# A change to a kernel

A Trainium2 kernel in Tile. Each change is traced through the code before it is run; then its result is given, and at the end why.

## The inputs

From the reference program:

~~~python
D_MODEL = 1024
BATCH = 1
SEQ = 256
DEPTH = 1
DEC_BATCH = 1
DEC_SEQ = 2048
PAST_LEN = 128
GRID_W = 64
WIN_ROWS = 8
WIN_COLS = 16
NA_HEADS = 8
NA_HEAD_DIM = D_MODEL // 16
NA_WIDTH = NA_HEADS * NA_HEAD_DIM
F_GROUPS = 8
F_GROUP_DIM = D_MODEL // 16
F_WIDTH = F_GROUPS * F_GROUP_DIM
MIX_WIDTH = NA_WIDTH + F_WIDTH
IN_WIDTH = 4 * NA_WIDTH + 2 * F_WIDTH
Q_BLOCK_COLS = 16
N_COL_BLOCKS = GRID_W // Q_BLOCK_COLS
K_SLAB_COLS = 2 * Q_BLOCK_COLS
RMS_EPS = 1e-6
NEG_INF = -1e30
kernel_name = 'hybrid_na_fourier_encoder'
_drawn_inputs = setup_inputs
def setup_inputs(seed: int = 0) -> dict:
    key = jax.random.key(seed)
    ks = jax.random.split(key, 12)
    f32 = jnp.float32
    nrm = lambda k, shp: jax.random.normal(k, shp, f32)
    return {
        'x_prompt': nrm(ks[0], (BATCH, SEQ, D_MODEL)),
        'x_sample': nrm(ks[1], (DEC_BATCH, DEC_SEQ, D_MODEL)),
        'w_in': nrm(ks[2], (DEPTH, D_MODEL, IN_WIDTH)) * D_MODEL ** -0.5,
        'rpb': nrm(ks[3], (DEPTH, NA_HEADS, 2 * WIN_ROWS - 1, 2 * WIN_COLS - 1)) * 0.5,
        'w_fourier': nrm(ks[4], (DEPTH, F_WIDTH, F_WIDTH)) * F_WIDTH ** -0.5,
        'b_fourier': nrm(ks[5], (DEPTH, F_WIDTH)) * 0.01,
        'g_pre': 1.0 + 0.1 * nrm(ks[6], (DEPTH, D_MODEL)),
        'g_na': 1.0 + 0.1 * nrm(ks[7], (DEPTH, NA_WIDTH)),
        'g_f': 1.0 + 0.1 * nrm(ks[8], (DEPTH, F_WIDTH)),
        'w_out': nrm(ks[9], (DEPTH, MIX_WIDTH, D_MODEL)) * MIX_WIDTH ** -0.5,
        'g_post': 1.0 + 0.1 * nrm(ks[10], (DEPTH, D_MODEL)),
    }
def setup_inputs(seed=0):
    import zlib
    import numpy as np
    out = dict(_drawn_inputs(seed))
    spreads = {}
    factors = {'b_fourier': 7.811}
    for name, (base, spread) in spreads.items():
        noise = np.random.default_rng([zlib.crc32(name.encode()), seed]).standard_normal(out[name].shape)
        drawn = base * np.exp(spread * noise) if base else spread * noise
        out[name] = __import__('jax').numpy.asarray(drawn.astype(out[name].dtype))
    for name, factor in factors.items():
        out[name] = (out[name] * factor).astype(out[name].dtype)
    return out
~~~

## The kernel

This version passes the check below. Parts that the changes do not touch are left out, as marked.

~~~python
from collections import deque
from contextlib import ExitStack
import numpy as np
import concourse.bacc as bacc
import concourse.bass as bass
import concourse.tile as tile
from concourse import mybir
from concourse.bass_utils import run_bass_kernel_spmd
F32 = mybir.dt.float32
F32R = mybir.dt.float32r
I32 = mybir.dt.int32
AF = mybir.ActivationFunctionType
ALU = mybir.AluOpType
PSUM = bass.MemoryType.PSUM
DRAM = bass.MemoryType.DRAM
TP, TS = 256, 2048
T = TP + TS
D = 1024
KC = 8
NA = 512
EPS = 1e-6
# ... lines 22 to 27 stand in the diff
    n1 = np.arange(128)
    f1 = np.zeros((128, 128))
    for k1 in range(64):
        f1[:, 2 * k1] = np.cos(2 * np.pi * ((k1 * n1) % 128) / 128)
        f1[:, 2 * k1 + 1] = np.sin(2 * np.pi * ((k1 * n1) % 128) / 128) if k1 else (-1.0) ** n1
    c["f1"] = f1
    nrm = 1.0 / np.sqrt(2048 * 64)
    n2 = np.arange(16)
    d = np.zeros((128, 16, 128))
    for g in range(16):
        for kl in range(4):
            k1 = 4 * g + kl
            for k2 in range(16):
                if k1:
                    k = k1 + 128 * k2
                elif k2 < 8:
                    k = 128 * k2
                else:
                    k = 64 + 128 * (k2 - 8)
                co = np.cos(2 * np.pi * ((n2 * k) % 2048) / 2048) * nrm
                si = np.sin(2 * np.pi * ((n2 * k) % 2048) / 2048) * nrm
                ca = k2 * 4 + kl
                cb = 64 + ca
                r0 = (kl * 2) * 16 + n2
                r1 = (kl * 2 + 1) * 16 + n2
# ... lines 53 to 73 left out
    for b in range(2):
        s = slice(64 * b, 64 * b + 64)
# ... lines 76 to 79 left out
    for p in range(128):
        cc = 31 - p % 32
        for b in range(2):
            qc = 32 * b + cc
            ws = min(max(qc - 8, 0), 48)
            kc = 24 * b + np.arange(40)
            cm[p, b] = np.where((kc >= ws) & (kc < ws + 16), 0.0, BIG)
# ... lines 87 to 92 left out
    c["rmask"] = rm
    return {k: np.ascontiguousarray(v.astype(np.float32)) for k, v in c.items()}
def layout(inp):
    a = {}
    x = np.concatenate([inp["x_prompt"].reshape(TP, D), inp["x_sample"].reshape(TS, D)], 0)
    a["xn"] = x
    a["xt"] = x.reshape(18, 128, KC, 128).transpose(0, 3, 2, 1)
    w = inp["w_in"][0].reshape(KC, 128, 6, 512)
    q, k, v, za, u, zf = [w[:, :, i] for i in range(6)]
    a["wvu"] = np.stack([m[:, :, h * 256:(h + 1) * 256].reshape(2, 4, 128, 256).transpose(0, 2, 1, 3)
                         for m in (v, u) for h in range(2)])
    a["wz"] = np.stack([m[:, :, h * 128:(h + 1) * 128].transpose(1, 0, 2) for m in (zf, za, k, q) for h in range(4)])
# ... lines 105 to 110 left out
    a["bf"] = inp["b_fourier"][0].reshape(4, 128).T
    a["gpre"] = inp["g_pre"][0].reshape(KC, 128).T
    a["gmix"] = np.concatenate([inp["g_na"][0], inp["g_f"][0]]).reshape(8, 128).T
    a["wo"] = inp["w_out"][0].reshape(2, 4, 128, D)
    a["gpost"] = inp["g_post"][0].reshape(1, D)
    return {k: np.ascontiguousarray(v) for k, v in a.items()}
def pbc(ap, n=128):
    return bass.AP(tensor=ap.tensor, offset=ap.offset, ap=[[0, n]] + [list(d) for d in ap.ap[1:]])
def newton(nc, y, s, t):
    if y.shape[-1] == 1:
        nc.vector.scalar_tensor_tensor(out=t, in0=y, scalar=s, in1=y, op0=ALU.mult, op1=ALU.mult)
    else:
        nc.vector.tensor_tensor(out=t, in0=y, in1=y, op=ALU.mult)
        nc.vector.tensor_tensor(out=t, in0=t, in1=s, op=ALU.mult)
    nc.vector.tensor_scalar(t, t, -0.5, 1.5, ALU.mult, ALU.add)
def rsqrt_act(nc, pool, dst, ssum, n, scale):
    s = pool.tile([128, n], F32, tag="rs", name="rs")
    nc.vector.tensor_scalar(s, ssum, scale, EPS, ALU.mult, ALU.add)
    y = pool.tile([128, n], F32, tag="ry", name="ry")
    nc.scalar.activation(y, s, AF.Sqrt)
    nc.vector.reciprocal(y, y)
    t = pool.tile([128, n], F32, tag="rt", name="rt")
    newton(nc, y, s, t)
    nc.vector.tensor_tensor(out=dst, in0=y, in1=t, op=ALU.mult)
def rsqrt_dve(nc, pool, dst, ssum, n, scale):
    s = pool.tile([128, n], F32, tag="ds", name="ds")
    nc.vector.tensor_scalar(s, ssum, scale, EPS, ALU.mult, ALU.add)
    i = pool.tile([128, n], I32, tag="di", name="di")
    nc.vector.tensor_scalar(i, s.bitcast(I32), 1, None, ALU.logical_shift_right)
    nc.vector.tensor_scalar(i, i, -1, 0x5F3759DF, ALU.mult, ALU.add)
    y = i.bitcast(F32)
    t = pool.tile([128, n], F32, tag="dt", name="dt")
    for k in range(3):
        newton(nc, y, s, t)
        o = dst if k == 2 else pool.tile([128, n], F32, tag="dy%d" % k, name="dy")
        nc.vector.tensor_tensor(out=o, in0=y, in1=t, op=ALU.mult)
        y = o
def mm3(nc, out, lh, ll, rh, rl, first, last):
    nc.tensor.matmul(out, lh, rh, start=first, stop=False)
    nc.tensor.matmul(out, lh, rl, start=False, stop=False)
    nc.tensor.matmul(out, ll, rh, start=False, stop=last)
def build(tc, A, O):
    nc = tc.nc
    es = ExitStack()
    es.enter_context(tc.manual_schedule(engines={mybir.EngineType.PE}))
    cst = es.enter_context(tc.tile_pool(name="cst", bufs=1))
    dr = es.enter_context(tc.tile_pool(name="dr", bufs=1, space=DRAM))
# ... lines 158 to 160 left out
    zD = dr.tile([2, 512, T], F32, name="zD")
# ... lines 162 to 165 left out
    oD = dr.tile([T, D], F32, name="oD")
    yD = dr.tile([2, 4, 128, T], F32, name="yD")
    ident = cst.tile([128, 128], F32, name="ident")
# ... lines 169 to 172 left out
    gmix = cst.tile([128, KC], F32, name="gmix")
# ... lines 174 to 176 left out
    invf = cst.tile([128, 18], F32, name="invf")
    inva = cst.tile([128, 18], F32, name="inva")
    dnyq = cst.tile([128, 2], F32, name="dnyq")
    cm = cst.tile([128, 2, 40], F32, name="cm")
    rmask = cst.tile([128, 11], F32, name="rmask")
# ... lines 182 to 184 left out
    st = ph.enter_context(tc.tile_pool(name="st", bufs=2))
    hp = ph.enter_context(tc.tile_pool(name="hp", bufs=1))
    ps = ph.enter_context(tc.tile_pool(name="psA", bufs=5, space=PSUM))
# ... lines 188 to 196 left out
    def split(raw, shape, g, eng):
        eng.tensor_tensor(out=raw, in0=raw, in1=g.unsqueeze(2).to_broadcast(shape), op=ALU.mult)
        wh = gt(shape, F32R, "wh")
        nc.scalar.copy(wh, raw)
        wl = gt(shape, F32R, "wl")
        nc.vector.tensor_tensor(out=wl, in0=raw, in1=wh.bitcast(F32), op=ALU.subtract)
        return wh, wl
    WS = [128, 4, 256]
# ... lines 205 to 210 left out
    raws = [load(WS, A["wvu"][0, 0], "wr")]
# ... lines 212 to 216 left out
    for j in range(2):
        wh = gt(WS, F32R, "wh")
        wl = gt(WS, F32R, "wl")
        w.append((wh, wl))
    def split0(j):
        wh, wl = w[j]
# ... lines 223 to 228 left out
    def proj_tok(out, cols, w):
        for k in range(KC):
            wh, wl = w[k // 4]
# ... lines 232 to 244 left out
    for c in range(18):
# ... lines 246 to 256 left out
        sq = st.tile([128, 128], F32, tag="sq", name="sq")
# ... lines 258 to 260 left out
        if c == 16:
            raws = load_vu(1)
# ... lines 263 to 283 left out
    raws = load_vu(2)
# ... lines 285 to 294 left out
    for half in range(2):
        w = split_vu(raws, nc.gpsimd)
        if half == 0:
            raws = load_vu(3)
        hs = slice(half * 256, half * 256 + 256)
# ... lines 300 to 322 left out
    for b in range(16):
        kind, blk = divmod(b, 4)
        wh, wl = nw
# ... lines 326 to 328 left out
        for cs in CH:
# ... lines 330 to 342 left out
            if kind < 2:
                nc.scalar.activation(f[:, :n], f[:, :n], AF.Silu)
                nc.sync.dma_start(zD[kind, rows, cs], f[:, :n])
            else:
                dst = kD if kind == 2 else qD
                fh = st.tile([128, 512], F32R, tag="fh", name="fh", bufs=2)
                nc.scalar.copy(fh[:, :n], f[:, :n])
                nc.gpsimd.tensor_tensor(out=f[:, :n].bitcast(F32R), in0=f[:, :n], in1=fh[:, :n].bitcast(F32),
                                        op=ALU.subtract)
                for i, src in enumerate((fh[:, :n].bitcast(F32), f[:, :n])):
                    nc.sync.dma_start(dst[blk, i, :, :, cs].rearrange("d h t -> h d t"), src)
# ... lines 354 to 362 left out
    def load_d(j):
        return load([128, 8, 128], A["d2"][:, 8 * j:8 * j + 8, :], "d2")
    zgs = [load_z(0)]
    d2 = [load_d(0)]
    zgs.append(load_z(1))
    d2.append(load_d(1))
    ph.close()
    kp0 = es.enter_context(tc.tile_pool(name="kp0", bufs=1, side="right"))
    tp = es.enter_context(tc.tile_pool(name="tp", bufs=1, side="right"))
    jl = es.enter_context(tc.tile_pool(name="jl", bufs=3, side="right"))
    pq_ = ExitStack()
    sqp = pq_.enter_context(tc.tile_pool(name="sqp", bufs=1, side="right"))
    sqs = sqp.tile([128, T], F32, name="sqs")
    ab = pf.enter_context(tc.tile_pool(name="ab", bufs=1))
    ps = pf.enter_context(tc.tile_pool(name="psF", bufs=4, space=PSUM))
    pg = ExitStack()
    sm = pg.enter_context(tc.tile_pool(name="smF", bufs=1))
    f256 = sm.tile([128, 2, 258], F32, name="f256")
    nc.sync.dma_start(f256, A["f256"])
    up = sm.tile([128, 2, 512], F32, name="up")
    nc.sync.dma_start(up, uD.rearrange("(t p) c -> p t c", p=128))
    cs2 = sm.tile([128, 2, 128], F32, name="cs2")
    nc.sync.dma_start(cs2, A["cs"])
    wf = sm.tile([128, 4, 512], F32, name="wf")
    nc.sync.dma_start(wf, A["wf"])
    AB = []
    for c in range(4):
        th = ab.tile([128, 2, NCOL], F32R, name=f"abh{c}")
        tl = ab.tile([128, 2, NCOL], F32R, name=f"abl{c}")
        AB.append((th, tl))
    def split_ps(dh, dl, src):
        nc.scalar.copy(dh, src)
        nc.vector.tensor_tensor(out=dl, in0=src, in1=dh.bitcast(F32), op=ALU.subtract)
    def stage2(gq, zg, c):
        th, tl = AB[c]
        p = ps.tile([128, 4, 128], F32, tag="b", name="pab")
# ... lines 399 to 401 left out
        for m in range(2):
            src = p[:, :, m * 64:m * 64 + 64].rearrange("p g (k l) -> p g k l", l=4)
            v = lambda a: a[:, m, :1024].rearrange("p (k q g l) -> p q g k l", k=16, q=4, g=4)[:, gq]
            split_ps(v(th), v(tl), src)
        if gq == 0:
            p = ps.tile([128, 2], F32, tag="a", name="pny")
            nc.tensor.matmul(p, zg[0][:, c * 128:c * 128 + 128], dnyq, start=True, stop=True)
            split_ps(th[:, :, 1024:1025], tl[:, :, 1024:1025], p.unsqueeze(2))
        if gq == 2:
            p = ps.tile([128, 2, 129], F32, tag="a", name="pup")
# ... lines 412 to 416 left out
    def pq(m):
        th, tl = [], []
        for c in range(4):
# ... lines 420 to 422 left out
            p = ps.tile([128, 512], F32, tag="a", name="ppq")
            nc.tensor.matmul(p, cs2[:, m, :], wf[:, c, :], start=True, stop=True)
            split_ps(h[:, c % 2, :], l[:, c % 2, :], p)
            th.append(h[:, c % 2, :])
            tl.append(l[:, c % 2, :])
        PQ.append((th, tl))
    for gq in range(4):
        for c in range(4):
            stage2(gq, zgs[gq], c)
        if gq < 2:
            zgs.append(load_z(gq + 2))
# ... lines 434 to 437 left out
    def load_k(pool, pr, nq=4):
        kk, jobs = [], []
        n = 2 * T // nq
        for i in range(2):
            t = pool.tile([128, 2, T], F32R, tag="k%d" % i, name="kt")
            kk.append(t.rearrange("p h (r c) -> p h r c", c=64))
            for q in range(nq):
                src = kD[pr, i].rearrange("d h t -> d (h t)")[:, q * n:q * n + n]
                src = bass.AP(tensor=src.tensor, offset=src.offset, ap=[[0, 2]] + [list(x) for x in src.ap])
                dst = t.rearrange("p h t -> p (h t)")[:, q * n:q * n + n].bitcast(F32)
                jobs.append((dst, src))
        return kk, jobs
    def load_t(pr):
        tt = tp.tile([128, 2, 2, 480], F32, tag="tt", name="tt")
        jobs = []
        R = A["rp"]
        for b in range(2):
            for rr in range(4):
                src = bass.AP(tensor=R.tensor, offset=R.offset + (rr * 96 + pr * 24) * 79 + (8 if b == 0 else 0),
                              ap=[[1, 32], [79, 24], [1, 40]])
                jobs.append((tt[32 * rr:32 * rr + 32, b].rearrange("p h (i x) -> p (h i) x", x=40), src))
        return tt, jobs
    def mask_t(tt, b, h):
# ... lines 461 to 474 stand in the diff
            t = jl.tile([128, 2, 128], F32, tag="vm", name="vm", bufs=6)
            blk = key % 9
            nc.sync.dma_start(t, vD[:, 4 * blk:4 * blk + 4, :, pr * 128:pr * 128 + 128]
                              .rearrange("b r c e -> (r c) b e"))
            vmain[pr, key] = t
# ... lines 480 to 486 stand in the diff
                g = dict(k0=4, nr=8, t0=4, blks=[1, 2])
            elif rb == 8:
                g = dict(k0=28, nr=8, t0=0, blks=[7 + 9, 8 + 9])
            else:
                g = dict(k0=4 * rb - 4, nr=11, t0=0, blks=[rb - 1, rb, rb + 1])
            g["rb"] = rb
            g["pr"] = pr
            for b in range(2):
                for h in range(2):
                    units.append((g, b, h))
        return units
    def prep(g):
        rb, pr = g["rb"], g["pr"]
        cs = slice(pr * 128, pr * 128 + 128)
        ts = slice(rb * 256, rb * 256 + 256)
        q = jl.tile([128, 2, 256], F32R, tag="q", name="q", bufs=3)
        nc.sync.dma_start(q.bitcast(F32), qD[pr, :, :, :, ts].rearrange("i d h t -> (i d) h t"))
        g["q"] = q
        g["v"] = [get_v(pr, x) for x in g["blks"]]
        ve = jl.tile([88, 2, 128], F32, tag="ve", name="ve", bufs=3)
        for b in range(2):
            c0 = 0 if b == 0 else 24
            nc.sync.dma_start(ve[:8 * g["nr"], b, :], vD[1 - b, g["k0"]:g["k0"] + g["nr"], c0:c0 + 8, cs])
        g["ve"] = ve
        za = jl.tile([128, 256], F32, tag="za", name="za", bufs=3)
        nc.sync.dma_start(za, zD[1, cs, ts])
        g["za"] = za
    U = [units_of(pr) for pr in range(4)]
    knext, jobs = load_k(kp0, 0, 2)
# ... lines 516 to 527 stand in the diff
    sm = pg.enter_context(tc.tile_pool(name="smY", bufs=2))
    m0 = sm.tile([128, 1], F32, name="m0", bufs=1)
    for e in range(4):
        Y = sm.tile([128, T], F32, tag="Y", name="Y", bufs=1)
        for ti in range(3):
            n = 386 if ti == 2 else 384
            cs = slice(384 * ti, 384 * ti + n)
            p1 = ps.tile([128, 512], F32, tag="a", name="py1")
            p2 = ps.tile([128, 512], F32, tag="b", name="py2")
            es_ = slice(e * 128, e * 128 + 128)
            for m, p in ((0, p1), (1, p2)):
                for c in range(4):
                    mm3(nc, p[:, :n], PQ[m][0][c][:, es_], PQ[m][1][c][:, es_],
                        AB[c][0][:, m, cs], AB[c][1][:, m, cs], c == 0, c == 3)
            t1 = sm.tile([128, 386], F32, tag="t1", name="t1", bufs=3)
            nc.scalar.activation(t1[:, :n], p1[:, :n], AF.Identity, bias=bfs[:, e:e + 1])
            if e == 0 and ti == 0:
                nc.scalar.activation(m0, t1[:, 0:1], AF.Exp, scale=0.0)
            def comb(out, sl, op, view=None):
                a, b = t1[:, sl], p2[:, sl]
                if view is not None:
                    a, b = view(a), view(b)
                nc.vector.tensor_tensor(out=out, in0=a, in1=b, op=op)
            nk = 4 if ti == 2 else 6
            k20 = 6 * ti
            v3 = lambda a: a.rearrange("p (k l) -> p k l", l=64)
            l0 = 1 if ti else 0
            Y3 = Y[:, TP:].rearrange("p (k l) -> p k l", l=128)
            comb(Y3[:, k20:k20 + nk, l0:64], slice(0, nk * 64), ALU.subtract, lambda a: v3(a)[:, :, l0:64])
            kend = 15 - k20 - nk
            comb(Y3[:, 15 - k20:kend if kend >= 0 else None:-1, 127:64:-1], slice(0, nk * 64), ALU.add,
# ... lines 559 to 561 left out
            if ti == 0:
                comb(Yt[:, 30:20:-2, 0:1], slice(64, 384), ALU.add, col)
            elif ti == 1:
                comb(Yt[:, 12:16:2, 0:1], slice(0, 128), ALU.subtract, col)
                comb(Yt[:, 20:16:-2, 0:1], slice(0, 128), ALU.add, col)
                comb(Yt[:, 1:9:2, 0:1], slice(128, 384), ALU.subtract, col)
                comb(Yt[:, 31:23:-2, 0:1], slice(128, 384), ALU.add, col)
            else:
                comb(Yt[:, 9:17:2, 0:1], slice(0, 256), ALU.subtract, col)
                comb(Yt[:, 23:15:-2, 0:1], slice(0, 256), ALU.add, col)
                comb(Y[:, TP + 1024:TP + 1025], slice(256, 257), ALU.subtract)
                comb(Y[:, 0:129], slice(257, 386), ALU.subtract)
                comb(Y[:, 255:128:-1], slice(258, 385), ALU.add)
        nc.sync.dma_start(yD[1, e], Y)
        for i in range(3):
            ts = slice(i * 768, i * 768 + 768)
            if e == 0:
                nc.scalar.activation(sqs[:, ts], Y[:, ts], AF.Square)
            else:
                sq = sm.tile([128, 768], F32, tag="sqf", name="sqf", bufs=2)
                nc.scalar.activation(sq, Y[:, ts], AF.Square)
# ... lines 583 to 595 stand in the diff
        p = ps.tile([128, 512], F32, tag="po", name="pr", bufs=2)
        nc.tensor.matmul(p[:1, :n], ones, sqs[:, js], start=True, stop=True)
        nc.scalar.copy(sqs[:1, js], p[:1, :n])
        if j == 4:
# ... lines 600 to 672 stand in the diff
            nc.sync.dma_start(oD[t * 128:t * 128 + 128, :], o)
        else:
            nc.vector.tensor_scalar(o[:, ns], p, invf[:, t:t + 1], None, ALU.mult)
    def a_norm(rb):
        p = ps.tile([128, 128], F32, tag="pv", name="pna")
# ... lines 678 to 845 stand in the diff
    arrays = {**layout({k: np.asarray(v) for k, v in inputs.items()}), **constants()}
    nc = bacc.Bacc("TRN2", target_bir_lowering=False, num_devices=1)
    A = {k: nc.dram_tensor(k, v.shape, mybir.dt.from_np(v.dtype), kind="ExternalInput").ap()
         for k, v in arrays.items()}
    O = {"yo": nc.dram_tensor("yo", (T, D), F32, kind="ExternalOutput").ap()}
    with tile.TileContext(nc) as tc:
        build(tc, A, O)
    r = run_bass_kernel_spmd(nc, [arrays], core_ids=[0])
    y = np.asarray(r.results[0]["yo"])
    return y[:TP].reshape(1, TP, D), y[TP:].reshape(1, TS, D)
~~~

## The check

Each version is built for the chip and then run in the instruction-level simulator with its race detector on. The run must end, and the outputs must be finite and agree with the reference within bounds. A version can fail by a data race, a semaphore race, a deadlock, NaN or inf, wrong values, a read of memory that it has not written, or a refusal by the build. The simulator fills memory that was never written with NaN and refuses most reads of bytes that still belong to an earlier tile. Tile gives a tile its slot at its first write; tiles of one tag take their slots in the order in which the code first writes them, while other ready work may be reordered; a deadlock over slots is found when the kernel is built.

## Change 1, to the kernel above

~~~diff
--- before.py
+++ after.py
@@ -22,6 +22,12 @@
 BIG = 1e30
 NCOL = 1154
 NG = 9
+ORDER = [0, 1, 8, 2, 3, 4, 5, 6, 7]
+LAG = 2
+FS = 9
+FN = 4
+YB = 3
+MAN = {mybir.EngineType.Activation, mybir.EngineType.DVE, mybir.EngineType.Pool}
 def constants():
     c = {}
     c["ident"] = np.eye(128, dtype=np.float32)
@@ -461,14 +467,10 @@
         v = tt[:, b, h].rearrange("p (i x) -> p i x", x=40)
         nc.gpsimd.tensor_tensor(out=v, in0=cm[:, b].unsqueeze(1).to_broadcast([128, 12, 40]), in1=v,
                                 op=ALU.subtract)
-    def mask_i(tt):
-        ti = tp.tile([128, 2, 2, 440], F32, tag="ti", name="ti")
-        for b in range(2):
-            for h in range(2):
-                nc.gpsimd.tensor_tensor(out=ti[:, b, h].rearrange("p (i x) -> p i x", x=40),
-                                        in0=tt[:, b, h, :440].rearrange("p (i x) -> p i x", x=40),
-                                        in1=rmask.unsqueeze(2).to_broadcast([128, 11, 40]), op=ALU.add)
-        return ti
+    def mask_i(ti, tt, b, h):
+        nc.gpsimd.tensor_tensor(out=ti[:, b, h].rearrange("p (i x) -> p i x", x=40),
+                                in0=tt[:, b, h, :440].rearrange("p (i x) -> p i x", x=40),
+                                in1=rmask.unsqueeze(2).to_broadcast([128, 11, 40]), op=ALU.add)
     vmain = {}
     def get_v(pr, key):
         if (pr, key) not in vmain:
@@ -480,7 +482,7 @@
         return vmain[pr, key]
     def units_of(pr):
         units = []
-        for rb in [0, 1, 8, 2, 3, 4, 5, 6, 7]:
+        for rb in ORDER:
             if rb == 0:
                 g = dict(k0=0, nr=4, t0=4, blks=[0])
             elif rb == 1:
@@ -516,12 +518,13 @@
     for d, x in jobs:
         nc.sync.dma_start(d, x)
     ttn, jobs = load_t(0)
+    tin = tp.tile([128, 2, 2, 440], F32, tag="ti", name="ti")
     for d, x in jobs:
         nc.sync.dma_start(d, x)
     for b in range(2):
         for h in range(2):
             mask_t(ttn, b, h)
-    tin = mask_i(ttn)
+            mask_i(tin, ttn, b, h)
     prep(U[0][0][0])
     prep(U[0][4][0])
     pg = ExitStack()
@@ -583,13 +586,16 @@
                 (nc.gpsimd if e < 3 else nc.vector).tensor_tensor(out=sqs[:, ts], in0=sqs[:, ts], in1=sq, op=ALU.add)
     pg.close()
     pf.close()
+    ET = mybir.EngineType
+    es.enter_context(tc.manual_schedule(engines=MAN))
     pt = ExitStack()
     jp = pt.enter_context(tc.tile_pool(name="jp", bufs=2))
     sm = pt.enter_context(tc.tile_pool(name="smA", bufs=2))
     ps = pt.enter_context(tc.tile_pool(name="psT", bufs=1, space=PSUM))
     ptb = [ps.tile([128, 512], F32, name=f"ptb{i}") for i in range(2)]
-    ysq = None
-    gpb = None
+    ysq = sm.tile([128, T], F32, name="ysq", bufs=1)
+    wo1 = sm.tile([128, 2, 4, D], F32R, name="wo1", bufs=1)
+    gpb = sm.tile([128, D], F32, name="gpb", bufs=1)
     def f_norm(j):
         js = slice(512 * j, min(T, 512 * j + 512))
         n = js.stop - js.start
@@ -600,73 +606,55 @@
             nc.sync.dma_start(sD, sqs[:1, :])
             ss = sm.tile([128, 18], F32, tag="ss", name="ss", bufs=1)
             nc.sync.dma_start(ss, sD.rearrange("o (t p) -> p (o t)", p=128))
-            rsqrt_dve(nc, sm, invf, ss, 18, 1.0 / 512)
-    def load_wo(half):
-        r = []
-        for c in range(4):
-            raw = sm.tile([128, D], F32, tag="of", name="wor")
-            nc.sync.dma_start(raw, A["wo"][half, c])
-            g = gmix[:, half * 4 + c:half * 4 + c + 1]
-            wh = sm.tile([128, D], F32R, tag="wo", name="woh", bufs=8)
-            nc.scalar.activation(wh, raw, AF.Copy, scale=g)
-            wl = sm.tile([128, D], F32R, tag="wo", name="wol", bufs=8)
-            nc.vector.scalar_tensor_tensor(out=wl, in0=raw, scalar=g, in1=wh.bitcast(F32), op0=ALU.mult,
-                                           op1=ALU.subtract)
-            r.append((wh, wl))
-        return r
+            return ss
+    def wo_load(half, c):
+        raw = sm.tile([128, D], F32, tag="of", name="wor")
+        nc.sync.dma_start(raw, A["wo"][half, c])
+        return raw
+    def wo_split(half, c, raw, wh, wl):
+        g = gmix[:, half * 4 + c:half * 4 + c + 1]
+        nc.scalar.activation(wh[:, c], raw, AF.Copy, scale=g)
+        nc.vector.scalar_tensor_tensor(out=wl[:, c], in0=raw, scalar=g, in1=wh[:, c].bitcast(F32), op0=ALU.mult,
+                                       op1=ALU.subtract)
+    tiles = [{"t": t, "half": 1} for t in range(18)]
+    tiles += [{"t": 2 * rb + j, "half": 0} for rb in ORDER for j in range(2)]
+    for a, b in zip(tiles, tiles[1:]):
+        a["next"] = b
     def ys_load(d):
         t, half = d["t"], d["half"]
         ts = slice(t * 128, t * 128 + 128)
         n = 4 if half else 3
-        raw = sm.tile([128, 4, 128], F32, tag="yr", name="yr")
-        nc.sync.dma_start(raw[:, :n], yD[half, :n, :, ts].rearrange("c p t -> p c t"))
+        d["raw"] = sm.tile([128, 4, 128], F32, tag="yr", name="yr")
+        nc.sync.dma_start(d["raw"][:, :n], yD[half, :n, :, ts].rearrange("c p t -> p c t"))
         if half:
-            z = sm.tile([128, 4, 128], F32, tag="yz", name="yz", bufs=1)
-            nc.sync.dma_start(z, zD[0, :, ts].rearrange("(c p) t -> p c t", p=128))
-            nc.gpsimd.tensor_tensor(out=raw, in0=raw, in1=z, op=ALU.mult)
-        d["raw"] = raw
+            d["z"] = sm.tile([128, 4, 128], F32, tag="yz", name="yz", bufs=1)
+            nc.sync.dma_start(d["z"], zD[0, :, ts].rearrange("(c p) t -> p c t", p=128))
+    def ys_mul(d):
+        if d["half"]:
+            nc.gpsimd.tensor_tensor(out=d["raw"], in0=d["raw"], in1=d["z"], op=ALU.mult)
     def ys_split(d):
-        t, n = d["t"], 4 if d["half"] else 3
-        raw = d["raw"]
+        n = 4 if d["half"] else 3
         h = sm.tile([128, 4, 128], F32R, tag="yh", name="yh")
         l = sm.tile([128, 4, 128], F32R, tag="yl", name="yl")
-        parts = [(slice(0, n), raw[:, :n])]
-        if n == 3:
-            parts.append((3, d["last"][:, (t % 2) * 128:(t % 2) * 128 + 128]))
-        for i, src in parts:
-            nc.scalar.copy(h[:, i], src)
-            nc.vector.tensor_tensor(out=l[:, i], in0=src, in1=h[:, i].bitcast(F32), op=ALU.subtract)
-        d["hl"] = (h, l)
-    fq = deque()
-    def run_piece():
-        fn, n, d = fq.popleft()
-        if "raw" not in d:
-            ys_load(d)
-        if "hl" not in d:
-            ys_split(d)
-        fn(d, n)
-        if fq:
-            e = fq[0][2]
-            if e is d and len(fq) > 1:
-                e = fq[1][2]
-            if e is not d:
-                if "raw" not in e:
-                    ys_load(e)
-                elif "hl" not in e:
-                    ys_split(e)
-    def out_half(hl, wo, n):
-        h, l = hl
-        ns = slice(n * 512, n * 512 + 512)
-        p = ps.tile([128, 512], F32, tag="po", name="po", bufs=2)
-        for c in range(4):
-            mm3(nc, p, h[:, c], l[:, c], wo[c][0][:, ns], wo[c][1][:, ns], c == 0, c == 3)
-        return p
-    def f_piece(state, n):
-        t = state["t"]
+        d["h"], d["l"] = h, l
+        nc.scalar.copy(h[:, :n], d["raw"][:, :n])
+        nc.vector.tensor_tensor(out=l[:, :n], in0=d["raw"][:, :n], in1=h[:, :n].bitcast(F32), op=ALU.subtract)
+    def ys_last(d):
+        h, l, src = d["h"], d["l"], d["last"]
+        nc.scalar.copy(h[:, 3], src)
+        nc.vector.tensor_tensor(out=l[:, 3], in0=src, in1=h[:, 3].bitcast(F32), op=ALU.subtract)
+    def ox_load(d):
+        t = d["t"]
+        tr = slice(t * 128, t * 128 + 128)
+        d["of"] = sm.tile([128, D], F32, tag="of", name="of2")
+        nc.sync.dma_start(d["of"], oD[tr, :])
+        d["xt"] = sm.tile([128, D], F32, tag="xt", name="xt")
+        nc.sync.dma_start(d["xt"], A["xn"][tr, :])
+    def f_evac(d, n, p):
+        t = d["t"]
         if n == 0:
-            state["o"] = sm.tile([128, D], F32, tag="xt", name="ofs")
-        p = out_half(state["hl"], wo, n)
-        o = state["o"]
+            d["o"] = sm.tile([128, D], F32, tag="xt", name="ofs")
+        o = d["o"]
         ns = slice(n * 512, n * 512 + 512)
         if n:
             nc.scalar.activation(o[:, ns], p, AF.Copy, scale=invf[:, t:t + 1])
@@ -678,168 +666,263 @@
         for j in range(2):
             t = 2 * rb + j
             nc.tensor.matmul(p[:, j:j + 1], ysq[:, t * 128:t * 128 + 128], ones, start=True, stop=True)
-        rsqrt_dve(nc, sm, inva[:, 2 * rb:2 * rb + 2], p[:, :2], 2, 1.0 / 512)
-    def a_piece(state, n):
-        t = state["t"]
+        rsq_ops(inva[:, 2 * rb:2 * rb + 2], p[:, :2], 2, 1.0 / 512, None)
+    def a_evac(d, n, p):
+        t = d["t"]
         tr = slice(t * 128, t * 128 + 128)
         if n == 0:
-            if t % 2 == 0:
-                a_norm(t // 2)
-            of = sm.tile([128, D], F32, tag="of", name="of2")
-            nc.sync.dma_start(of, oD[tr, :])
-            xt = sm.tile([128, D], F32, tag="xt", name="xt")
-            nc.sync.dma_start(xt, A["xn"][tr, :])
-            state["of"], state["xt"] = of, xt
-            state["sa"] = sm.tile([128, 4], F32, tag="sa", name="sa")
-        p = out_half(state["hl"], wo, n)
-        of, xt, sa = state["of"], state["xt"], state["sa"]
+            d["sa"] = sm.tile([128, 4], F32, tag="sa", name="sa")
+        of, xt, sa = d["of"], d["xt"], d["sa"]
         ns = slice(n * 512, n * 512 + 512)
         nc.vector.scalar_tensor_tensor(out=of[:, ns], in0=p, scalar=inva[:, t:t + 1], in1=of[:, ns],
                                        op0=ALU.mult, op1=ALU.add)
         jk = sm.tile([128, 512], F32, tag="jk", name="jk", bufs=1)
         nc.scalar.activation(jk, of[:, ns], AF.Square, accum_out=sa[:, n:n + 1])
         nc.gpsimd.tensor_tensor(out=of[:, ns], in0=of[:, ns], in1=gpb[:, ns], op=ALU.mult)
-        if n:
-            nc.vector.tensor_tensor(out=sa[:, 2:3], in0=sa[:, 0:1], in1=sa[:, 1:2], op=ALU.add)
-            rsqrt_dve(nc, sm, sa[:, 3:4], sa[:, 2:3], 1, 1.0 / D)
-            for ns in (slice(0, 512), slice(512, 1024)):
-                nc.vector.scalar_tensor_tensor(out=xt[:, ns], in0=of[:, ns], scalar=sa[:, 3:4], in1=xt[:, ns],
-                                               op0=ALU.mult, op1=ALU.add)
-                nc.sync.dma_start(O["yo"][tr, ns], xt[:, ns])
-    for t in range(18):
-        s = {"t": t, "half": 1}
-        for n in range(2):
-            fq.append((f_piece, n, s))
-    for pr in range(4):
-        kk, tt = knext, ttn
-        units = U[pr]
-        def scores(g, b, h):
-            n = g["nr"] * 40
-            kh, kl = kk
-            s = ps.tile([128, 440], F32, tag="s", name="s", bufs=3)
-            ql = g["q"][:, h, 128 * b:128 * b + 128]
-            ks = (slice(None), h, slice(g["k0"], g["k0"] + g["nr"]), slice(24 * b, 24 * b + 40))
-            nc.tensor.matmul(s[:, :n], ql, kh[ks], start=True, stop=False)
-            nc.tensor.matmul(s[:, :n], ql, kl[ks], start=False, stop=True)
-            w = jp.tile([128, 440], F32, tag="w", name="w", bufs=3)
-            m = jp.tile([128, 4], F32, tag="m", name="m", bufs=4)
-            tv = tin[:, b, h, :] if g["nr"] == 11 else tt[:, b, h, g["t0"] * 40:g["t0"] * 40 + n]
-            nc.vector.tensor_tensor_reduce(out=w[:, :n], in0=s[:, :n], in1=tv, scale=1.0, scalar=3.0e38,
-                                           op0=ALU.add, op1=ALU.min, accum_out=m[:, 0:1])
-            nc.scalar.activation(w[:, :n], w[:, :n], AF.Exp, bias=m[:, 0:1], scale=-1.0, accum_out=m[:, 1:2])
-            nc.vector.reciprocal(m[:, 2:3], m[:, 1:2])
-            e = jp.tile([128, 440], F32, tag="e", name="e", bufs=3)
-            w3 = w[:, :n].rearrange("p (i x) -> p i x", x=40)
-            nm = g["nr"] * 32
-            x0, xe = (0, 32) if b == 0 else (8, 0)
-            nc.gpsimd.tensor_scalar(e[:, :nm].rearrange("p (i x) -> p i x", x=32), w3[:, :, x0:x0 + 32],
-                                    m[:, 2:3], 1.0, ALU.mult, ALU.mult)
-            nc.gpsimd.tensor_scalar(e[:, nm:n].rearrange("p (i x) -> p i x", x=8), w3[:, :, xe:xe + 8],
-                                    m[:, 2:3], 1.0, ALU.mult, ALU.mult)
-            return e
-        def chunks(g):
-            nr = g["nr"]
-            res = []
-            for j, v in enumerate(g["v"]):
-                res.append((128 * j, min(128, nr * 32 - 128 * j), v))
-            res.append((nr * 32, nr * 8, g["ve"]))
-            return res
-        cnt = [0]
-        def transp(g, b, h, w):
-            p = ptb[cnt[0] % 2]
-            ch = chunks(g)
-            for j, (c0, nk, v) in enumerate(ch):
-                nc.tensor.transpose(p[:nk, j * 128:j * 128 + 128], w[:, c0:c0 + nk], ident)
-            o = jp.tile([128, 512], F32, tag="pt", name="pt", bufs=4)
-            n = len(ch) * 128
-            if cnt[0] % 2 or (pr == 3 and cnt[0] % 8):
-                nc.scalar.copy(o[:, :n], p[:, :n])
+        if n == 0:
+            dq.append(lambda: nc.vector.tensor_scalar(sa[:, 2:3], sa[:, 0:1], 1.0 / D, EPS, ALU.mult, ALU.add))
+        else:
+            rsq_ops(sa[:, 3:4], sa[:, 1:2], 1, 1.0 / D, sa[:, 2:3])
+            for x in range(2):
+                dq.append(lambda x=x: a_out(d, x))
+    def a_out(d, x):
+        t = d["t"]
+        tr = slice(t * 128, t * 128 + 128)
+        of, xt, sa = d["of"], d["xt"], d["sa"]
+        ns = slice(512 * x, 512 * x + 512)
+        if True:
+            nc.vector.scalar_tensor_tensor(out=xt[:, ns], in0=of[:, ns], scalar=sa[:, 3:4], in1=xt[:, ns],
+                                           op0=ALU.mult, op1=ALU.add)
+            nc.sync.dma_start(O["yo"][tr, ns], xt[:, ns])
+    fq = deque((d, n) for d in tiles for n in range(2))
+    cur = []
+    dq = deque()
+    def dstep(k=2):
+        while k and dq:
+            dq.popleft()()
+            k -= 1
+    def rsq_ops(dst, ssum, n, scale, add):
+        s = sm.tile([128, n], F32, tag="ds", name="ds")
+        i = sm.tile([128, n], I32, tag="di", name="di")
+        V = nc.vector
+        def first():
+            if n == 1:
+                V.scalar_tensor_tensor(out=s, in0=ssum, scalar=scale, in1=add, op0=ALU.mult, op1=ALU.add)
             else:
-                nc.vector.tensor_copy(o[:, :n], p[:, :n])
-            cnt[0] += 1
-            return o
-        def pv(g, b, pts):
-            p = ps.tile([128, 128], F32, tag="pv", name="pv")
-            ch = chunks(g)
-            for j, (c0, nk, v) in enumerate(ch):
-                for h in range(2):
-                    hs = slice(64 * h, 64 * h + 64)
-                    nc.tensor.matmul(p[hs, :], v[:nk, b, hs], pts[h][:nk, j * 128:j * 128 + 128],
-                                     start=j == 0, stop=j == len(ch) - 1)
-            rb = g["rb"]
-            r3 = lambda a: a.rearrange("p (r c) -> p r c", c=64)[:, :, 32 * b:32 * b + 32]
-            ts = slice(rb * 256, rb * 256 + 256)
-            p3 = p.rearrange("p (r c) -> p r c", c=32)[:, :, ::-1]
-            nc.vector.tensor_tensor(out=r3(g["y"]), in0=p3, in1=r3(g["za"]), op=ALU.mult)
-            if pr == 0:
-                nc.scalar.activation(r3(ysq[:, ts]), p3, AF.Square)
+                V.tensor_scalar(s, ssum, scale, EPS, ALU.mult, ALU.add)
+        dq.append(first)
+        dq.append(lambda: V.tensor_scalar(i, s.bitcast(I32), 1, None, ALU.logical_shift_right))
+        dq.append(lambda: V.tensor_scalar(i, i, -1, 0x5F3759DF, ALU.mult, ALU.add))
+        y = i.bitcast(F32)
+        t = sm.tile([128, n], F32, tag="dt", name="dt")
+        for k in range(3):
+            o = dst if k == 2 else sm.tile([128, n], F32, tag="dy%d" % k, name="dy")
+            if n == 1:
+                dq.append(lambda y=y: V.scalar_tensor_tensor(out=t, in0=y, scalar=s, in1=y, op0=ALU.mult,
+                                                             op1=ALU.mult))
             else:
-                sq = jp.tile([128, 4, 32], F32, tag="sqa", name="sqa", bufs=2)
-                nc.scalar.activation(sq, p3, AF.Square)
-                nc.gpsimd.tensor_tensor(out=r3(ysq[:, ts]), in0=r3(ysq[:, ts]), in1=sq, op=ALU.add)
-            if b == 1:
-                if pr < 3:
-                    nc.sync.dma_start(yD[0, pr, :, ts], g["y"])
-                else:
-                    for j in range(2):
-                        s = {"t": 2 * rb + j, "half": 0, "last": g["y"]}
-                        for n in range(2):
-                            fq.append((a_piece, n, s))
-        ws, pts = {}, {}
-        L1, L2 = 2, 1
-        nu = len(units)
-        if pr == 3:
-            while fq:
-                run_piece()
-            wo = load_wo(0)
-            gpb = sm.tile([128, D], F32, name="gpb", bufs=1)
-            nc.sync.dma_start(gpb, pbc(A["gpost"]))
-        jobs, tjobs = [], []
-        for i in range(nu + L1 + L2):
-            if i < nu:
-                g, b, h = units[i]
-                if b == 0 and h == 0:
-                    if i + 8 < nu:
-                        prep(units[i + 8][0])
-                    elif pr < 3:
-                        prep(U[pr + 1][i + 8 - nu][0])
-                    g["y"] = jp.tile([128, 256], F32, tag="y", name="y", bufs=3)
-                if i == 4 and pr:
-                    tin = mask_i(tt)
-                if i == 13 and pr < 3:
-                    ttn, tjobs = load_t(pr + 1)
-                if tjobs and i % 2 == 0:
-                    nc.sync.dma_start(*tjobs.pop(0))
-                if pr < 3 and i in (31, 32, 33, 34):
-                    mask_t(ttn, (i - 31) // 2, (i - 31) % 2)
-                if pr == 0 and i == 1:
-                    ysq = sm.tile([128, T], F32, name="ysq", bufs=1)
-                    wo = load_wo(1)
-                if pr == 0 and 3 <= i < 8:
-                    f_norm(i - 3)
-                if pr == 0 and i == 8:
+                dq.append(lambda y=y: V.tensor_tensor(out=t, in0=y, in1=y, op=ALU.mult))
+                dq.append(lambda: V.tensor_tensor(out=t, in0=t, in1=s, op=ALU.mult))
+            dq.append(lambda: V.tensor_scalar(t, t, -0.5, 1.5, ALU.mult, ALU.add))
+            dq.append(lambda y=y, o=o: V.tensor_tensor(out=o, in0=y, in1=t, op=ALU.mult))
+            y = o
+    def fill(k):
+        while k > 0:
+            if not cur:
+                if not fq:
+                    return
+                d, n = fq[0]
+                if n == 0 and not d["half"] and "last" not in d:
+                    return
+                fq.popleft()
+                e = d.get("next")
+                if n == 0:
+                    if not d["half"]:
+                        ys_last(d)
+                    if e:
+                        ys_mul(e)
+                        if "next" in e:
+                            ys_load(e["next"])
+                elif e:
+                    ys_split(e)
+                    dstep()
+                    if not e["half"]:
+                        ox_load(e)
+                cur.append([d, n, 0, ps.tile([128, 512], F32, tag="po", name="po", bufs=2)])
+            d, n, j, p = cur[0]
+            half, t = d["half"], d["t"]
+            if not half and t % 2 == 0 and n == 0 and j == 6:
+                a_norm(t // 2)
+            ns = slice(n * 512, n * 512 + 512)
+            c, x = divmod(j, 3)
+            wh, wl = WO[half]
+            lh = d["l"] if x == 2 else d["h"]
+            rh = wl if x == 1 else wh
+            nc.tensor.matmul(p, lh[:, c], rh[:, c, ns], start=j == 0, stop=j == 11)
+            k -= 1
+            cur[0][2] += 1
+            if j == 11:
+                cur.pop()
+                if not half and n == 0 and t % 2 == 0:
+                    dstep(99)
+                (f_evac if half else a_evac)(d, n, p)
+    cnt = [0]
+    def scores(u):
+        g, b, h = u["g"], u["b"], u["h"]
+        nr = g["nr"]
+        n = nr * 40
+        kh, kl = KK[u["pr"]]
+        s = ps.tile([128, 440], F32, tag="s", name="s", bufs=3)
+        ql = g["q"][:, h, 128 * b:128 * b + 128]
+        ks = (slice(None), h, slice(g["k0"], g["k0"] + nr), slice(24 * b, 24 * b + 40))
+        nc.tensor.matmul(s[:, :n], ql, kh[ks], start=True, stop=False)
+        nc.tensor.matmul(s[:, :n], ql, kl[ks], start=False, stop=True)
+        w = jp.tile([128, 440], F32, tag="w", name="w", bufs=3)
+        m = jp.tile([128, 4], F32, tag="m", name="m", bufs=4)
+        tv = TI[u["pr"]][:, b, h, :] if nr == 11 else TT[u["pr"]][:, b, h, g["t0"] * 40:g["t0"] * 40 + n]
+        nc.vector.tensor_tensor_reduce(out=w[:, :n], in0=s[:, :n], in1=tv, scale=1.0, scalar=3.0e38,
+                                       op0=ALU.add, op1=ALU.min, accum_out=m[:, 0:1])
+        dstep()
+        nc.scalar.activation(w[:, :n], w[:, :n], AF.Exp, bias=m[:, 0:1], scale=-1.0, accum_out=m[:, 1:2])
+        u["w"], u["m"] = w, m
+    def soft(u):
+        w, m, nr = u["w"], u["m"], u["g"]["nr"]
+        n = nr * 40
+        nc.vector.reciprocal(m[:, 2:3], m[:, 1:2])
+        dstep()
+        e = jp.tile([128, 440], F32, tag="e", name="e", bufs=3)
+        w3 = w[:, :n].rearrange("p (i x) -> p i x", x=40)
+        nm = nr * 32
+        x0, xe = (0, 32) if u["b"] == 0 else (8, 0)
+        nc.gpsimd.tensor_scalar(e[:, :nm].rearrange("p (i x) -> p i x", x=32), w3[:, :, x0:x0 + 32],
+                                m[:, 2:3], 1.0, ALU.mult, ALU.mult)
+        nc.gpsimd.tensor_scalar(e[:, nm:n].rearrange("p (i x) -> p i x", x=8), w3[:, :, xe:xe + 8],
+                                m[:, 2:3], 1.0, ALU.mult, ALU.mult)
+        u["e"] = e
+    def chunks(g):
+        nr = g["nr"]
+        res = []
+        for j, v in enumerate(g["v"]):
+            res.append((128 * j, min(128, nr * 32 - 128 * j), v))
+        res.append((nr * 32, nr * 8, g["ve"]))
+        return res
+    def transp(u):
+        p = ptb[cnt[0] % 2]
+        ch = chunks(u["g"])
+        for j, (c0, nk, v) in enumerate(ch):
+            nc.tensor.transpose(p[:nk, j * 128:j * 128 + 128], u["e"][:, c0:c0 + nk], ident)
+        o = jp.tile([128, 512], F32, tag="pt", name="pt", bufs=4)
+        n = len(ch) * 128
+        if cnt[0] % 2 or (u["pr"] == 3 and cnt[0] % 8):
+            nc.scalar.copy(o[:, :n], p[:, :n])
+        else:
+            nc.vector.tensor_copy(o[:, :n], p[:, :n])
+        dstep()
+        cnt[0] += 1
+        u["pt"] = o
+    def pv(u0, u1):
+        g, b, pr = u1["g"], u1["b"], u1["pr"]
+        p = ps.tile([128, 128], F32, tag="pv", name="pv")
+        ch = chunks(g)
+        for j, (c0, nk, v) in enumerate(ch):
+            for h, u in ((0, u0), (1, u1)):
+                hs = slice(64 * h, 64 * h + 64)
+                nc.tensor.matmul(p[hs, :], v[:nk, b, hs], u["pt"][:nk, j * 128:j * 128 + 128],
+                                 start=j == 0, stop=j == len(ch) - 1)
+        rb = g["rb"]
+        r3 = lambda a: a.rearrange("p (r c) -> p r c", c=64)[:, :, 32 * b:32 * b + 32]
+        ts = slice(rb * 256, rb * 256 + 256)
+        p3 = p.rearrange("p (r c) -> p r c", c=32)[:, :, ::-1]
+        if b == 0:
+            g["y"] = jp.tile([128, 256], F32, tag="y", name="y", bufs=YB)
+        nc.vector.tensor_tensor(out=r3(g["y"]), in0=p3, in1=r3(g["za"]), op=ALU.mult)
+        dstep()
+        if pr == 0:
+            nc.scalar.activation(r3(ysq[:, ts]), p3, AF.Square)
+        else:
+            sq = jp.tile([128, 4, 32], F32, tag="sqa", name="sqa", bufs=2)
+            nc.scalar.activation(sq, p3, AF.Square)
+            nc.gpsimd.tensor_tensor(out=r3(ysq[:, ts]), in0=r3(ysq[:, ts]), in1=sq, op=ALU.add)
+        if b == 1:
+            if pr < 3:
+                nc.sync.dma_start(yD[0, pr, :, ts], g["y"])
+            else:
+                for d in tiles[18:]:
+                    if d["t"] // 2 == rb:
+                        d["last"] = g["y"][:, (d["t"] % 2) * 128:(d["t"] % 2) * 128 + 128]
+    UU = [dict(pr=pr, g=g, b=b, h=h) for pr in range(4) for g, b, h in U[pr]]
+    NU = len(UU) // 4
+    WO = {1: (wo1[:, 0], wo1[:, 1])}
+    KK = {0: knext}
+    TT, TI = {0: ttn}, {0: tin}
+    jobs, tjobs = [], []
+    raws = {}
+    for s in range(len(UU) + LAG + 2):
+        pr, i = divmod(s, NU)
+        if s < len(UU):
+            u = UU[s]
+            if s + 8 < len(UU) and u["b"] == 0 and u["h"] == 0:
+                prep(UU[s + 8]["g"])
+        if pr < 3:
+            if i == (9 if pr == 0 else 4):
+                if pr == 0:
                     pq_.close()
                     kp1 = pt.enter_context(tc.tile_pool(name="kp1", bufs=1, side="right"))
-                ws[i] = scores(g, b, h)
-                if pr == 0 and i == 0:
-                    for x in ptb:
-                        nc.vector.memset(x, 0.0)
-                if i == (8 if pr == 0 else 4) and pr < 3:
-                    knext, jobs = load_k(kp1 if pr % 2 == 0 else kp0, pr + 1, 8)
-                if jobs and (i % 2 == 1 or pr == 0 and i in (10, 12)):
-                    d, x = jobs.pop(0)
-                    nc.sync.dma_start(d, x)
-            if fq and (i >= 10 if pr == 3 else (pr * nu + i) % 3 == 2 and (pr or i >= 8)):
-                run_piece()
-            j = i - L1
-            if 0 <= j < nu:
-                pts[j] = transp(*units[j], ws.pop(j))
-            j = i - L1 - L2
-            if 0 <= j < nu and units[j][2] == 1:
-                pv(units[j][0], units[j][1], (pts.pop(j - 1), pts.pop(j)))
-        assert not jobs and not tjobs
-    while fq:
-        run_piece()
+                KK[pr + 1], jobs = load_k(kp0 if pr % 2 else kp1, pr + 1, 8)
+            if jobs and (i % 2 == 1 or pr == 0 and i in (10, 12)):
+                nc.sync.dma_start(*jobs.pop(0))
+            if i == 13:
+                TT[pr + 1], tjobs = load_t(pr + 1)
+            if tjobs and i % 2 == 0:
+                nc.sync.dma_start(*tjobs.pop(0))
+        if pr == 0 and i < 4:
+            raws[i] = wo_load(1, i)
+        if s == 0:
+            ys_load(tiles[0])
+        if s == FS - 2:
+            ys_mul(tiles[0])
+            ys_load(tiles[1])
+        if s == FS - 1:
+            ys_split(tiles[0])
+        if s == 3 * NU:
+            kt = [kp0.tile([128, 2, T], F32R, tag="k%d" % x, name="kt") for x in range(2)]
+            WO[0] = [k.rearrange("p h t -> p (h t)")[:, :4 * D].rearrange("p (c n) -> p c n", c=4) for k in kt]
+            nc.sync.dma_start(gpb, pbc(A["gpost"]))
+        if pr == 3 and i < 4:
+            raws[i] = wo_load(0, i)
+        if s < len(UU):
+            scores(u)
+        if s == 0:
+            for x in ptb:
+                nc.vector.memset(x, 0.0)
+        if 0 < s <= len(UU):
+            soft(UU[s - 1])
+        if pr == 0 and FN <= i < FN + 5:
+            ss = f_norm(i - FN)
+        if s >= FS:
+            fill(4 if s < 3 * NU + 8 else 12)
+        j = s - LAG
+        if 0 <= j < len(UU):
+            transp(UU[j])
+        j = s - LAG - 1
+        if 0 <= j < len(UU) and UU[j]["h"] == 1:
+            pv(UU[j - 1], UU[j])
+        if pr == 0 and 2 <= i < 6:
+            wo_split(1, i - 2, raws.pop(i - 2), *WO[1])
+        if pr == 3 and 2 <= i < 6:
+            wo_split(0, i - 2, raws.pop(i - 2), *WO[0])
+        if s == FN + 6:
+            rsqrt_dve(nc, sm, invf, ss, 18, 1.0 / 512)
+        if pr < 3 and 31 <= i < 35:
+            mask_t(TT[pr + 1], (i - 31) // 2, (i - 31) % 2)
+        if 0 < pr < 4 and i in (2, 4, 6, 8):
+            if i == 2:
+                TI[pr] = tp.tile([128, 2, 2, 440], F32, tag="ti", name="ti")
+            x = i // 2 - 1
+            mask_i(TI[pr], TT[pr], x // 2, x % 2)
+    while fq or cur:
+        fill(12)
+    dstep(99)
     pt.close()
     es.close()
 def kernel(**inputs):
~~~

### Trace

1. The diff, hunk by hunk.
 - Constants: `ORDER`, `LAG = 2`, `FS = 9`, `FN = 4`, `YB = 3`, `MAN` (Activation, DVE, Pool).
 - `mask_i` now writes one (b, h) part of a `ti` tile that the caller makes.
 - `units_of` uses `ORDER`; the list is unchanged.
 - `tin` is made before the mask loop.
 - After the phase closes, `tc.manual_schedule(engines=MAN)` is entered; `ysq`, `wo1`, `gpb` are made early in `sm`.
 - `f_norm` returns `ss`; weight loading is cut into `wo_load` (tag `of`) and `wo_split`; y work becomes `ys_load`, `ys_mul`, `ys_split`, `ys_last` (tags `yr`, `yz`, `yh`, `yl`); `ox_load` uses `of`, `xt`.
 - `a_norm` and `a_evac` push Vector work on `dq`; `dstep` pops it two at a time; `rsq_ops` builds the closures.
 - `fill` issues single output matmuls into tag `po`; attention becomes a flat loop over `s` with `scores`, `soft`, `transp`, `pv`; half-0 weights go to `kp0`.

2. Mask tiles. Does `mask_i` read unmasked `tt`? For pr 0, `mask_t` precedes it in the same loop body, both on Pool. For later pr, `mask_t(TT[pr+1])` runs at i = 31..34 and `mask_i` at i = 2, 4, 6, 8 of the next pr. `TI` is read only for `nr == 11`, which begins at the fourth group, i = 12. All four parts are written by then.

3. PSUM space. `ptb0`, `ptb1` take 2 banks, `s` 3, `po` 2 and `pv` 1: 8 banks of 8. Tag `pv` has no `bufs`, so it takes the pool's `bufs=1`: a single slot.

4. Weights for half 1. `wo_load(1, i)` at s = 0..3, `wo_split` at s = 2..5. The third `of` tile needs the first one's slot, freed by `wo_split` later in step 2. Only the DMA is held, and SP is not in `MAN`. The first matmul reading `wo1` is at s = 9. Closed.

5. Weights for half 0. K tiles: pr 0 in `kp0`, pr 1 in `kp1`, pr 2 in `kp0`, pr 3 in `kp1`. NU = 36. At s = 108 `kt` takes the tags `k0`, `k1` of `kp0`; the first write is at s = 110, after the last pr 2 score at s = 107. The view needs 4·1024 = 4096 of 2·2304 = 4608 elements. It fits.

6. Half-1 feeding. `ys_load(tiles[0])` at 0, `ys_mul` and `ys_load(tiles[1])` at 7, `ys_split(tiles[0])` at 8, `fill` from 9. `yz` has one slot, and every `ys_mul` precedes the next `ys_load`. No circle.

7. Score pipeline. `w` (3 slots) of unit s-3 was read in `soft` at s-2; `e` of unit s-4 was transposed at s-2; `pt` (4 slots) of unit s-6 was consumed by `pv` no later than s-2. The rotations hold.

8. Rate of `fill`. Steps 9..115 issue 4 matmuls each: 107·4 = 428. Half 1 needs 18·24 = 432. At s = 116 `fill(12)` issues the last 4, then 8 of tile t = 0, half 0. Its `last` is set by `pv` of units 110, 111 at s = 111+3 = 114, so it is available. From then on 12 go out per step, 24 per tile.

9. Does tag `y` with 3 slots block? Group gi of pr 3 first writes `y` at s = 112+4gi. The slot of group 0 is wanted at s = 124; `ys_last` for its second tile (t = 1) comes at s = 118. Each later group shifts both by 4. Closed.

10. Is the deferred read in `a_norm` early enough for its one-slot tile? `a_norm` makes `p = ps.tile([128, 128], F32, tag="pv", name="pna")`, writes it with PE, then `rsq_ops(inva[...], p[:, :2], 2, ...)` only appends closures. The read of `p` is `first`: `V.tensor_scalar(s, ssum, scale, EPS, ...)`, emitted when popped from `dq`. First case, t = 0: at s = 116 j reaches 6, `a_norm(0)` runs, and `dq` is empty because no `a_evac` has run. `transp` calls `dstep()`, popping `first`. Then `pv` of unit 113 takes the slot. Order is good here.

11. The second case, t = 2. s = 117: t = 0, n = 0 ends, 8 of n = 1. s = 118: n = 1 ends, 8 of t = 1, n = 0. s = 119: that ends, 8 of n = 1. s = 120: 4 more end t = 1, n = 1, and `a_evac(d, 1, p)` runs. It calls `rsq_ops` with n = 1: 3 closures plus 3 rounds of 3, so 12, then two `a_out`: at least 14 entries. The `dstep(99)` after j == 11 needs `n == 0 and t % 2 == 0`; here n = 1, t = 1, so it does not fire.

12. Still in that `fill`, tile t = 2 begins. Its `last` was set at s = 118 (unit 115 + 3), so the gate is open. The n == 0 branch calls `ys_last`, `ys_mul`, `ys_load`, with no `dstep`. Eight matmuls j = 0..7 are issued, and `a_norm(1)` runs at j == 6. Its `first` is behind at least 14 entries.

13. Next in s = 120: `transp(UU[118])` with one `dstep()`, two entries popped, at least 12 still ahead of `first`. Then j = 117, h = 1, so `pv(UU[116], UU[117])` makes a new `pv` tile, writes it by matmul, and issues `nc.vector.tensor_tensor(out=r3(g["y"]), in0=p3, ...)`. Its `dstep()` follows this read.

14. Can another order save it? The only slot of `pv` belongs to `pna` until its last accessor, `first`, is done. The new tile's matmul waits for that. The Vector multiply waits for the matmul. `first` comes after the multiply in the Vector stream, and `MAN` includes DVE, so that order is kept; the Trainium skill also gives the Vector queue as strict FIFO. The circle is `first` → multiply → matmul → slot → `first`. The `dstep(99)` for t = 2 comes at s = 121, after the multiply in trace order.

15. Remaining places. `rsqrt_dve(invf)` at s = 10 precedes the first `f_evac`: 12 matmuls from s = 9 finish at s = 11. `ox_load` for t = 0 comes at s = 114, after the last `wo_split` at s = 113 has used `of`. Neither fails.

16. Forecast: the slot circle on tag `pv` at s = 120 holds on every schedule, since both PE and DVE are held in code order and the tag has one bank. Scheduling finds it while the kernel is being built, before any value can be wrong. A deadlock is expected.

Verdict before the run: it deadlocks (chance of passing: 4 in 100).

### Result

The version deadlocked.

~~~text
DeadlockException: Deadlock detected!
Tile vm_10158 (needed by I-10159, InstDMACopy from kernel.py::479) is waiting for a slot of tag 'vm' (without tag= or offset=, a tile's tag is its name) of pool 'jl' (bufs=6); all of that tag's slots are held by vm_9523, vm_9525, vm_9659, vm_9661, vm_9805, vm_9928.
Tile ve_10160 (needed by I-10161, InstDMACopy from kernel.py::511) is waiting for a slot of tag 've' (without tag= or offset=, a tile's tag is its name) of pool 'jl' (bufs=3); all of that tag's slots are held by ve_9663, ve_9807, ve_9930.
Tile za_10163 (needed by I-10164, InstDMACopy from kernel.py::514) is waiting for a slot of tag 'za' (without tag= or offset=, a tile's tag is its name) of pool 'jl' (bufs=3); all of that tag's slots are held by za_9666, za_9810, za_9933.
Tile q_10415 (needed by I-10416, InstDMACopy from kernel.py::505) is waiting for a slot of tag 'q' (without tag= or offset=, a tile's tag is its name) of pool 'jl' (bufs=3); all of that tag's slots are held by q_10156, q_9803, q_9926.
Tile yr_10332 (needed by I-10333, InstDMACopy from kernel.py::628) is waiting for a slot of tag 'yr' (without tag= or offset=, a tile's tag is its name) of pool 'smA' (bufs=2); all of that tag's slots are held by yr_10075, yr_10196.
Tile pv_10222 (needed by I-10223, InstMatmult from kernel.py::830) is waiting for a slot of tag 'pv' (without tag= or offset=, a tile's tag is its name) of pool 'psT' (bufs=1); all of that tag's slots are held by pna_10205.
Tile of2_10288 (needed by I-10289, InstDMACopy from kernel.py::650) is waiting for a slot of tag 'of' of pool 'smA' (bufs=2); all of that tag's slots are held by of2_10031, of2_10136.
Tile xt_10290 (needed by I-10291, InstDMACopy from kernel.py::652) is waiting for a slot of tag 'xt' (without tag= or offset=, a tile's tag is its name) of pool 'smA' (bufs=2); all of that tag's slots are held by xt_10033, xt_10138.
[cut]
~~~

## Trying a fix

Step 14 of the trace found this circle: pv_10222, needed by the matmul I-10223, waits for the only slot of tag 'pv' in psT, held by pna_10205, whose deferred read `first` sits behind the backlog in `dq`. The message is cut after its xt line.

~~~diff
--- before.py
+++ after.py
@@ -753,5 +753,7 @@
             half, t = d["half"], d["t"]
             if not half and t % 2 == 0 and n == 0 and j == 6:
+                dstep(99)
                 a_norm(t // 2)
+                dstep(1)
             ns = slice(n * 512, n * 512 + 512)
             c, x = divmod(j, 3)
~~~

The older entries, about 14, drain first, so `dstep(1)` pops exactly `first` and issues the only read of `pna` before any later `pv` tile. FIFO order of `dq` is kept, so the two-slot tags ds, di, dt and dy rotate as before. The drained `a_out` calls need only work already issued. No space is added. The remaining risk is a second circle or wrong values behind this first fault; the other printed rotations recount cleanly. Chance of passing: 84 in 100.

The patched version passed the check.

The run confirms that the two calls around `a_norm` close the circle and that no second fault hid behind it; the patched version was not run on a chip. The patch cures the fault. "about 14" holds for t = 2, but `dq` is empty at t = 0 and holds 25 entries at t = 14, the last even tile in `ORDER`. It gives up the spacing of those older Vector operations, not the deferral of the rest of the new chain.

## Why change 1 failed

The deciding rule is Tile's slot release together with the code's `manual_schedule`: a tile's release depends on all its accessors, and the engines in `MAN` keep code order, so a reader deferred past the next `pv` tile's consumer can never run.

The kernel before the change was protected by calling `rsqrt_dve` directly inside `a_norm`, which issued the read at once. Its `manual_schedule` also held only PE in code order, not DVE.

On a chip. The build stops while the instructions are being ordered, so no program exists and nothing reaches a chip.

The trace in hindsight. The forecast was right, and its cause is the one that the message prints. Steps 10 to 14 decided it, and they hold. The count of at least 14 is exact at t = 2: `scores` and `soft` at s = 120 pop what was left of the earlier entries. The other printed waits are likely consequences of the stalled `pv` matmul. Step 15's other places were left untouched, and the patched version passed with them.

To carry over. When a change defers the last reader of a tile whose tag has n slots into a queue of closures on an engine kept in code order, count the entries ahead of that reader. Check that it is issued before any instruction on that engine that depends on a later tile of the same tag that has no other slot to take; with one slot that is the next tile.
